# A change to a kernel

A Trainium2 kernel in raw Bass. Each change is traced through the code before it is run; then its result is given, and at the end why.

## The inputs

From the reference program:

~~~python
D_MODEL = 1024
BATCH = 1
SEQ = 1024
DEPTH = 1
GRID_W = 64
CTX_LEN = 256
HEAD_DIM = 64
A_HEADS = 4
A_KV_HEADS = 2
A_WIDTH = A_HEADS * HEAD_DIM
A_KV_WIDTH = A_KV_HEADS * HEAD_DIM
HY_WIDTH = 256
HY_ORDER = 2
HY_IN = (HY_ORDER + 1) * HY_WIDTH
HY_BANDS = 16
HY_EMB_DIM = 1 + 2 * HY_BANDS
HY_HIDDEN = 64
HY_FILTER_CH = 2 * HY_ORDER * HY_WIDTH
HY_FAST_DECAY = 0.3
HY_SLOW_DECAY = 1.5
HY_TARGET = 1e-2
D_HEADS = 4
D_VALUE_DIM = 2 * HEAD_DIM
D_WIDTH = D_HEADS * D_VALUE_DIM
D_QK_WIDTH = D_HEADS * 2 * HEAD_DIM
MIX_WIDTH = A_WIDTH + HY_WIDTH + D_WIDTH
IN_SPLITS = (A_WIDTH, A_WIDTH + A_KV_WIDTH, A_WIDTH + 2 * A_KV_WIDTH, A_WIDTH + 2 * A_KV_WIDTH + HY_IN, A_WIDTH + 2 * A_KV_WIDTH + HY_IN + D_QK_WIDTH, A_WIDTH + 2 * A_KV_WIDTH + HY_IN + 2 * D_QK_WIDTH)
IN_WIDTH = A_WIDTH + 2 * A_KV_WIDTH + HY_IN + 2 * D_QK_WIDTH + D_WIDTH
D_FF = 2816
ROPE_THETA = 10000.0
Q_BLOCK = 128
EPS = 1e-6
BLK = 128
NEG_INF = -1e30
SWA_WINDOW = 128
A_Q_HEADS = 4
def setup_inputs(seed=0):
    out = dict(first_inputs(seed))
    for name, value in second_inputs(seed + 1).items():
        if name != "x":
            out[name + "_2"] = value
    return out
def setup_inputs(seed=0):
    import zlib
    import numpy as np
    out = dict(_drawn_inputs(seed))
    spreads = {}
    factors = {'norm1_g': 7.293,
     'norm2_g': 5.349,
     'qn_a': 8.0,
     'kn_a': 8.0,
     'qn_d': 8.0,
     'kn_d': 8.0,
     'lam_q1': 8.0,
     'lam_k1': 8.0,
     'lam_q2': 8.0,
     'lam_k2': 8.0,
     'hy_conv_b': 3.788,
     'hy_fb3': 4.727,
     'hy_freq': 8.0,
     'g_out': 5.864,
     'ffn_conv_b': 8.0,
     'sinks_2': 64.0,
     'rel_bias_2': 7.745,
     'mla_q_norm_2': 8.0,
     'mla_kv_norm_2': 8.0,
     'b_route_group_2': 27.206,
     'b_route_expert_2': 21.636}
    for name, (base, spread) in spreads.items():
        noise = np.random.default_rng([zlib.crc32(name.encode()), seed]).standard_normal(out[name].shape)
        drawn = base * np.exp(spread * noise) if base else spread * noise
        out[name] = jnp.asarray(drawn.astype(out[name].dtype))
    for name, factor in factors.items():
        out[name] = (out[name] * factor).astype(out[name].dtype)
    return out
~~~

## The kernel

This version passes the check below. Parts that the changes do not touch are left out, as marked.

~~~python
import numpy as np
import concourse.bass as bass
from concourse import mybir
F32 = mybir.dt.float32
U32 = mybir.dt.uint32
ALU = mybir.AluOpType
ACT = mybir.ActivationFunctionType
AX = mybir.AxisListType
MUL, ADD, SUB, MAX = ALU.mult, ALU.add, ALU.subtract, ALU.max
T = 1024
EPS = 1e-6
MAGIC = 12582912.0
# ... lines 13 to 19 left out
CCOLS = [("ident", 128), ("ones", 128), ("o1024", 128), ("o256", 128), ("o128", 128), ("blk64", 128),
# ... lines 21 to 48 left out
    def step(self, *events):
        self.n += 1
        self.newest = (self.sem, self.n)
        for event in events:
            self.at[event] = self.newest
        return self.sem, 1
    def last(self):
        return self.newest
    def wait_ge(self, sem, n):
        if self.passed.get(sem.name, 0) < n:
            self.passed[sem.name] = n
            self.e.wait_ge(sem, n)
class Turns:
    def __init__(self, nc, engine, name, n):
        self.engine, self.sems, self.counts, self.i = engine, [nc.alloc_semaphore(f"{name}{k}") for k in range(n)], [0] * n, 0
# ... lines 64 to 66 left out
    def turn(self, *events):
        i = self.i
        self.i = (i + 1) % len(self.sems)
        self.counts[i] += 16
        for event in events:
            self.engine.at[event] = (self.sems[i], self.counts[i])
        return self.sems[i], 16
def emit(at, programs):
    asks, told = [[p, next(p, None)] for p in programs], {}
    while any(a[1] is not None for a in asks):
        went = False
        for a in asks:
            while a[1] is not None and a[1] in at:
# ... lines 80 to 89 left out
def build(nc, X, out):
    arena = nc.alloc_sbuf_tensor("arena", [128, TOTAL], F32)
    psum = nc.alloc_psum_tensor("ps", [128, 8, 512], F32)
    vt, st, gt, dma = nc.vector, nc.scalar, nc.gpsimd, nc.sync
    at = {}
    V, A, G, P, S = (Engine(nc, e, n, at) for e, n in ((vt, "dve"), (st, "act"), (gt, "pool"), (nc.tensor, "pe"), (dma, "sp")))
    LD = Turns(nc, S, "sp_dma", 12)
    GD = Turns(nc, G, "gather", 16)
    def sb(off, n, p0=0, p1=128):
        assert off + n <= TOTAL
        return arena[p0:p1, off:off + n]
# ... lines 101 to 103 left out
    def par(name, i=None, p0=0, p1=128):
        o, n = PO[name]
        return sb(M_P + o, n, p0, p1) if i is None else sb(M_P + o + i, 1, p0, p1)
# ... lines 107 to 109 left out
    def bk(b, n=512, p0=0, p1=128, off=0):
        return psum[p0:p1, b, off:off + n]
    mm, turn, ident = nc.tensor.matmul, nc.tensor.transpose, con("ident")
# ... lines 113 to 118 left out
    held, bank = {b: [] for b in range(8)}, {}
    def claim(*banks):
        for b in banks:
            for event in held[b]:
                P.wait_ge(*(yield event))
            held[b] = []
    def ring(ids):
        i = 0
        while True:
            yield ids[i % len(ids)]
            i += 1
# ... lines 130 to 191 left out
        held[b] = [("modc", i)]
    def act_mod_row(i):
        A.wait_ge(*(yield ("modr", i)))
        st.activation(sb(MROW + i * 256, 256), bk(MBANK[i], 256), ACT.Copy).then_inc(*A.step(("modc", i)))
# ... lines 196 to 204 left out
        held[5] = held[6] = [("mod", 7)]
# ... lines 206 to 212 left out
        held[7] = [("mod", i)]
# ... lines 214 to 239 left out
        st.activation(y, y, ACT.Exp, scale=-0.5).then_inc(*A.step(done))
# ... lines 241 to 254 left out
        held[b] = [("nx", q)]
    def dve_mean_square(q):
        src, c0, n, width, parts = norms0[q]
# ... lines 258 to 262 left out
    def dve_normalise(q):
        src, c0, n, width, parts = norms0[q]
# ... lines 265 to 268 left out
        for k in (0, 1, 3, 4, 6, 7):
            xx = sb(src + k * width + c0, n)
            vt.tensor_tensor(xx, xx, sb(RS0[q], n), MUL).then_inc(*V.step(("normed", q)))
    def pool_normalise(q):
        src, c0, n, width, parts = norms0[q]
        G.wait_ge(*(yield ("nr", q)))
        for k in (2, 5):
            xx = sb(src + k * width + c0, n)
# ... lines 277 to 293 left out
    def act_spectrum(tag, prev, b0):
        A.wait_ge(*(yield ("split",) + prev if prev else ("kesum", 1)))
        A.wait_ge(*(yield ("odd",) + tag))
        st.activation(sb(FW3, 1024).rearrange("p (a b) -> p a b", a=2), psum[:, b0 + 2:b0 + 4, :], ACT.Copy).then_inc(*A.step(("oddcopy",) + tag))
# ... lines 298 to 348 left out
        held[0] = held[1] = [("sine", 1)]
# ... lines 350 to 354 left out
        held[2] = held[3] = [("sine", 2)]
# ... lines 356 to 377 left out
        held[7] = [("rn",)]
# ... lines 379 to 392 left out
    def pe_kodd(k):
        n = nth["co"][k]
        P.wait_ge(*wready(n))
        for v in range(4):
            yield from claim(v)
            for i, j in enumerate((2, 3, 6, 7)):
# ... lines 399 to 402 left out
    def act_keven(k):
# ... lines 404 to 406 left out
        st.activation(sb(FW3, 1024).rearrange("p (a b) -> p a b", a=2), psum[:, 1:4:2, :], ACT.Copy).then_inc(*A.step(("kecopy", k)))
    def dve_keven(k):
# ... lines 409 to 411 left out
        for sign, op in enumerate((ADD, SUB)):
# ... lines 413 to 500 left out
    def act_squares(q, k0, k1):
        src, c0, n, width, parts = norms0[q]
        for k in range(k0, k1):
# ... lines 504 to 506 left out
            st.activation(sb(SQ0 + k % 2 * 512, n), sb(src + k * width + c0, n), ACT.Square).then_inc(*A.step(("square", q, k)))
    def act_front():
# ... lines 509 to 512 left out
        st.activation(scp[:, :, 0:2], sc, ACT.Copy).then_inc(*A.step(("silup",)))
# ... lines 514 to 522 left out
        st.activation(sb(H1, 1024, 0, 64), sb(A1, 1024, 0, 64), ACT.Sin).then_inc(*A.step(("h2",)))
# ... lines 524 to 555 left out
    def pe_hy_turn(f):
        cw = sb(CWS[f], 1024).rearrange("p (s r) -> p r s", r=4)
        P.wait_ge(*(yield ("conv3", f)))
        for e in range(2):
            b = hybank(f) + e
            yield from claim(b)
            for s in range(4):
                ins = turn(bk(b, 128, off=s * 128), cw[:, 2 * e + s // 2, s % 2 * 128:s % 2 * 128 + 128], ident)
            ins.then_inc(*P.step(("hyturn", f, e)))
            held[b] = [("hytok", f, e)]
    def act_hy_turn(f):
        for e in range(2):
            A.wait_ge(*(yield ("hyturn", f, e)))
            st.activation(vx[:, f // 2, 4 * e:4 * e + 4, (f % 2) * 128:(f % 2) * 128 + 128],
                          bk(hybank(f) + e).rearrange("p (a c) -> p a c", a=4), ACT.Copy).then_inc(*A.step(("hytok", f, e)))
# ... lines 571 to 573 left out
    def pe_conv(o):
# ... lines 575 to 581 left out
        else:
            for f in (4, 5):
                yield from pe_hy_turn(f)
            for i in range(2):
                yield from pe_job(i)
        for k in range(2):
            if o and k:
                yield from pe_job(2)
# ... lines 590 to 652 left out
        held[b] = held[b + 1] = [("hycopy", f)]
# ... lines 654 to 668 left out
    def act_hy_copy(f):
# ... lines 670 to 673 left out
        st.activation(sb(CVS[f] + 1, 1024).rearrange("p (a b) -> p a b", a=2), psum[:, b:b + 2, :], ACT.Copy).then_inc(*A.step(("hycopy", f)))
# ... lines 675 to 730 left out
    jobs = []
    for name, ch, half, g, qdst, kdst in (
# ... lines 733 to 736 left out
        if kdst is not None:
            jobs.append(("k", w, half * 128, g, -1, 256, kdst))
        for c0 in (0, 512):
            jobs.append(("k", w, half * 128, g, c0, 512, (qdst if kdst is None else kdst + 256) + c0))
    jobs[7:7] = [("v", nth["win_a"][1], 128, j, 0, 128, VA + j * 128) for j in range(10)]
    jobs += [("v", nth["win_d"][4 + h], 0, j, 0, 256, VD + j * 512 + 256 * h) for h in range(2) for j in range(10)]
    NJ = len(jobs)
    final = {job[1]: i for i, job in enumerate(jobs)}
    qk = [i for i in range(NJ) if jobs[i][0] == "k"]
    turn_of = {i: n for n, i in enumerate(qk)}
    def is_qk(i):
        return 0 <= i < NJ and i in turn_of
    def is_rope(i):
        return is_qk(i) and jobs[i][4] >= 0
    mod_at = [8, 11, 14, 17, 22, 27, 32, 36, 38, 40, 42, 44, 46, 48, 50, 52]
    roped = [i for i in qk if is_rope(i)]
    rope_turn = {i: u for u, i in enumerate(roped)}
    SWAP = [p ^ 1 for p in range(32)]
    LN0 = SC + 1024
    NRM = SC + 3072
    ROT = [SC + 2560, SC + 4608]
    def sp_qkv():
        yield from sp_weights(nth["win_a"][0], nth["win_d"][0])
        S.wait_ge(*(yield ("convd", 1, 1)))
        LD.ready()
        dma.dma_start(out=sb(ROPE, 2048), in_=X["rope"]).then_inc(*LD.turn(("rope",)))
        yield from sp_weights(nth["win_d"][0], nth["win_d"][2])
        n = nth["win_d"][2]
        for i in range(8, 24):
            if i > 9:
                S.wait_ge(*(yield ("macc", i - 2)))
            dma.dma_start(out=sb(late_buffer(i), 2048), in_=X["wmod"][i]).then_inc(lmod[i % 2], 16)
            if i in (9, 12, 13, 14, 15, 17):
# ... lines 770 to 778 stand in the diff
            if kind == "k":
                x = sb(HC + k * 256, size) if c0 < 0 else sb(HT + k * 1024 + c0, size)
                ins = mm(bk(b, size), sb(wat(n) + k * 256 + col, 128), x, k == 0, k == 7)
            else:
                x = sb(HC + k * 256 + g * 128, 128) if g < 2 else sb(HT + k * 1024 + (g - 2) * 128, 128)
                ins = mm(bk(b, size), x, sb(wat(n) + k * 256 + col, size), k == 0, k == 7)
# ... lines 785 to 796 stand in the diff
                b = next(sumb)
                yield from claim(b)
                P.wait_ge(*(yield ("qsq", i - 1)))
                bank[("qss", i - 1)] = b
                mm(bk(b, size), con("blk64"), sb(SC + t % 2 * 512, size), True, True).then_inc(*P.step(("qss", i - 1)))
                held[b] = [("qx", i - 1)]
            if i - 4 in mod_at:
                yield from pe_mod_sum(8 + mod_at.index(i - 4))
        yield from claim(7)
        P.wait_ge(*(yield ("lamq",)))
        mm(bk(7, 2), con("ones", 0, 64), sb(M_S + 120, 2, 0, 64), True, True).then_inc(*P.step(("lamp",)))
        held[7] = [("lame",)]
# ... lines 809 to 815 stand in the diff
                if kind == "v":
                    if dst >= late_buffer(15):
                        A.wait_ge(*(yield ("macc", 15)))
                    st.activation(sb(dst, size), bk(b, size), ACT.Copy).then_inc(*A.step(("qv", i)))
                else:
                    t = turn_of[i]
                    if t > 1:
                        A.wait_ge(*(yield ("qss", qk[t - 2])))
                    st.activation(sb(SC + t % 2 * 512, size), bk(b, size), ACT.Square).then_inc(*A.step(("qsq", i)))
            if is_qk(i - 1):
                t, size = turn_of[i - 1], jobs[i - 1][5]
                y = sb(LN0 + t % 2 * 512, size)
                A.wait_ge(*(yield ("qss", i - 1)))
                if t > 1:
                    A.wait_ge(*(yield ("qn", qk[t - 2])))
                st.activation(y, bk(bank[("qss", i - 1)], size), ACT.Ln, bias=con("eps")).then_inc(*A.step())
                adone()
# ... lines 833 to 835 left out
    def dve_qkv():
# ... lines 837 to 839 left out
        for i in range(NJ + 3):
            if is_qk(i - 1):
                kind, n, col, g, c0, size, dst = jobs[i - 1]
                t = turn_of[i - 1]
                w, y = sb(SC + 2048, size), sb(LN0 + t % 2 * 512, size)
                V.wait_ge(*(yield ("qe", i - 1)))
                vdone()
                vt.scalar_tensor_tensor(w, bk(bank[("qss", i - 1)], size), EPS, y, ADD, MUL).then_inc(*V.step(("qx", i - 1)))
# ... lines 848 to 852 left out
                if is_rope(i - 1):
                    u = rope_turn[i - 1]
                    N, r = sb(NRM + u % 2 * 512, size), sb(ROT[u % 2], size)
                    if u > 1:
                        V.wait_ge(*(yield ("qk", roped[u - 2])))
                    vt.scalar_tensor_tensor(N, bk(bank[("proj", i - 1)], size), par(g, 0), y, MUL, MUL).then_inc(*V.step(("qn", i - 1)))
# ... lines 859 to 861 left out
                    vt.tensor_tensor(r, r, sb(ROPE + 1024 + c0, size), MUL).then_inc(*V.step(("qr", i - 1)))
                else:
                    vt.scalar_tensor_tensor(sb(dst, size), bk(bank[("proj", i - 1)], size), par(g, 0), y, MUL, MUL).then_inc(*V.step(("qn", i - 1)))
# ... lines 865 to 876 left out
    def pool_qkv():
        G.wait_ge(*(yield ("rope",)))
        for i in range(NJ):
            if is_rope(i):
                c0, size, dst = jobs[i][4:7]
                u = rope_turn[i]
                N, r = sb(NRM + u % 2 * 512, size), sb(ROT[u % 2], size)
                G.wait_ge(*(yield ("qs", i)))
                gt.tensor_tensor(N, N, sb(ROPE + c0, size), MUL).then_inc(*G.step())
                gdone()
                G.wait_ge(*(yield ("qr", i)))
                gt.tensor_tensor(sb(dst, size), N, r, ADD).then_inc(*G.step(("qk", i)))
# ... lines 889 to 899 left out
    NU = len(units)
    sides = [(i, j) for i in range(NU) for j in range(2 if units[i][0] == "a" else 1)]
    side_of = {s: n for n, s in enumerate(sides)}
    groups = ((0, 256), (256, 256), (512, 128), (640, 128), (768, 128), (896, 128))
    def grouped(i):
        return i is not None and 0 <= i < NU and units[i][0] == "a"
    def probt(i, j, off, n):
        return sb(PTS[side_of[i, j] % 4] + off, n)
    def prob(i, j, n=1280):
        return sb(P0 + i % 3 * 2560 + j * 1280, n)
    def stat(i, name, n=1):
        return sb(ST + i % 6 * 8 + ("bias0", "bias1", "sum0", "sum1", "rec0", "rec1", "mix").index(name), n)
    def scores(j):
        return psum[:, 3 * j:3 * j + 3, :].rearrange("p a b -> p (a b)")[:, 0:1280]
    def norm_step(i):
        return divmod(i - 8, 6) if i > 7 else (0, -1)
    def pe_scores(i):
        kind, qt, h = units[i]
        q, key = (QA, KA) if kind == "a" else (QD, KD + h * 1280)
        yield from claim(*range(6))
        for c, n in ((0, 512), (512, 512), (1024, 256)):
            for j in range(2):
                ins = mm(bk(3 * j + c // 512, n), sb(q + h * 1024 + qt * 128, 128, 64 * j, 64 * j + 64), sb(key + c, n, 64 * j, 64 * j + 64), True, True)
                if c == 1024:
                    ins.then_inc(*P.step(("score", i, j)))
        for b in range(6):
            held[b] = [("cmax", i, b // 3)]
# ... lines 927 to 939 stand in the diff
        yield from claim(b)
        for j in range(2 if kind == "a" else 1):
            P.wait_ge(*(yield ("pt", i, j, 2)))
        for k in range(10):
            if kind == "a":
                for j in range(2):
                    ins = mm(bk(b, 128, 64 * j, 64 * j + 64), sb(VA + k * 128 + 64 * j, 64), probt(i, j, k * 128, 128), k == 0, k == 9)
            else:
                ins = mm(bk(b, 128), probt(i, 0, k * 128, 128), sb(VD + k * 512 + h * 128, 128), k == 0, k == 9)
        bank[("val", i)] = b
        ins.then_inc(*P.step(("val", i)))
        held[b] = [("yt4", i) if kind == "a" else ("y", i)]
    def pe_back(i, ttb):
        b = next(ttb)
        yield from claim(b)
        P.wait_ge(*(yield ("yt4", i)))
        bank[("back", i)] = b
        turn(bk(b, 128), sb(YA, 128), ident).then_inc(*P.step(("back", i)))
        held[b] = [("y", i)]
    def pe_features(qt, ttb):
        y = YTK + qt % 2 * 1024
        P.wait_ge(*(yield ("yn", qt)))
        for h2 in range(2):
            b = next(ttb)
            yield from claim(b)
            for k in range(4):
                ins = turn(bk(b, 128, off=k * 128), sb(y + (4 * h2 + k) * 128, 128), ident)
            bank[("feat", qt, h2)] = b
            ins.then_inc(*P.step(("feat", qt, h2)))
            held[b] = [("yt", qt, h2)]
# ... lines 970 to 988 stand in the diff
        x = side_of[i, j]
        for g in range(3):
            n = min(4, 10 - 4 * g) * 128
# ... lines 992 to 998 stand in the diff
            if grouped(q):
                A.wait_ge(*(yield ("back", q)))
                break
        st.activation(sb(YA, 128), bk(bank[("val", i)], 128), ACT.Copy).then_inc(*A.step(("yt4", i)))
    def act_exp(i):
        for j in range(2):
            A.wait_ge(*(yield ("cmax", i, j)))
            st.activation(prob(i, j), prob(i, j), ACT.Exp, bias=stat(i, f"bias{j}"), scale=-1.0,
                          accum_out=stat(i, f"sum{j}")).then_inc(*A.step(("exp", i, j)))
    def act_norm(qt, k):
        y, ss = YTK + qt % 2 * 1024, SSQ + qt % 2 * 8
        if k == 1:
            A.wait_ge(*(yield ("yin", qt)))
            for g, (c, n) in enumerate(groups):
                adone()
                st.activation(sb(BIG + 28672, n), sb(y + c, n), ACT.Square, accum_out=sb(ss + g, 1)).then_inc(*A.step(("yss", qt)))
        if k == 3:
            yield from act_rsqrt(sb(ss, 6), sb(EJ, 6), ("yx", qt), ("ye", qt))
        if k == 5:
            for h2 in range(2):
                A.wait_ge(*(yield ("feat", qt, h2)))
                b = bank[("feat", qt, h2)]
                for k in range(4):
                    f = 4 * h2 + k
                    to = sb(YT + f * 1024 + qt * 128, 128)
                    if f in (2, 3):
                        to = sb(YT + f * 1024, 1024).rearrange("p (s r) -> p r s", r=4)[:, qt // 2, qt % 2 * 128:qt % 2 * 128 + 128]
                    st.activation(to, bk(b, 128, off=k * 128), ACT.Copy, scale=par("gout", f)).then_inc(*A.step(("yt", qt, h2)))
    def act_attention():
# ... lines 1028 to 1039 stand in the diff
    def dve_cmax(i):
        for j in range(2):
            V.wait_ge(*(yield ("score", i, j)))
            if (i - 3, j) in side_of:
                V.wait_ge(*(yield ("turn", i - 3, j, 2)))
            vt.tensor_scalar(prob(i, j), scores(j), -SCALE, None, MUL, ALU.min, accum_out=stat(i, f"bias{j}")).then_inc(*V.step(("cmax", i, j)))
    def dve_combine(i):
        V.wait_ge(*(yield ("exp", i, 1)))
        vt.reciprocal(stat(i, "rec0", 2), stat(i, "sum0", 2)).then_inc(*V.step())
        if units[i][0] == "d":
            vdone()
            vt.scalar_tensor_tensor(stat(i, "mix"), stat(i, "sum0"), stat(i, "rec1"), NLAM, MUL, MUL).then_inc(*V.step())
            vdone()
            vt.scalar_tensor_tensor(prob(i, 0), prob(i, 1), stat(i, "mix"), prob(i, 0), MUL, ADD).then_inc(*V.step(("comb", i)))
    def dve_values(i):
        kind, qt, h = units[i]
        y = YTK + qt % 2 * 1024
        if qt > 1:
            V.wait_ge(*(yield ("feat", qt - 2, 1)))
        if kind == "a":
# ... lines 1060 to 1065 left out
    def dve_norm(qt, k):
# ... lines 1067 to 1076 left out
        if k == 4:
# ... lines 1078 to 1082 left out
            for g, (c, n) in enumerate(groups):
                vt.tensor_scalar(sb(y + c, n), sb(y + c, n), sb(ss + g, 1), None, MUL).then_inc(*V.step(("yn", qt)))
    def dve_attention():
        for i in range(NU + 3):
            if i < NU:
                yield from dve_cmax(i)
            if 0 < i <= NU:
                yield from dve_combine(i - 1)
            if i > 2 and not grouped(i - 3):
                yield from dve_values(i - 3)
            if grouped(i - 4):
                yield from dve_values(i - 4)
            yield from dve_norm(*norm_step(i))
        for k in range(norm_step(NU + 2)[1] + 1 if norm_step(NU + 2)[0] == 7 else 0, 6):
# ... lines 1097 to 1111 left out
    def sp_ffn():
        S.wait_ge(*(yield ("val", NU - 1)))
# ... lines 1114 to 1137 left out
        yield from claim(6 + tc)
        P.wait_ge(*(yield ("rsum", tc, 6)))
        mm(bk(6 + tc), con("o1024"), sb(SQSUM + tc * 512, 512), True, False)
        P.wait_ge(*(yield ("rsq", tc, 7)))
        mm(bk(6 + tc), con("o1024"), sb(SQ + 512, 512), False, True).then_inc(*P.step(("rss", tc)))
        held[6 + tc] = [("rx", tc)]
    def pe_wout():
        banks = ring(range(6))
        for i, (tc, f) in enumerate(halves):
            P.wait_ge(*(yield ("yt", 7 if tc else 6, 1)))
            n = nth["wout"][4 * tc + f // 2]
            b = next(banks)
            yield from claim(b)
            P.wait_ge(*wready(n))
            for k in range(8):
                ins = mm(bk(b), sb(wat(n) + k * 256 + f % 2 * 128, 128), sb(YT + k * 1024 + tc * 512, 512), k == 0, k == 7)
            bank[("wout", tc, f)] = b
            ins.then_inc(*P.step(("wout", tc, f), *([("w", n)] if f % 2 else [])))
            held[b] = [("xadd", tc, f)]
            if i == 1:
                yield from pe_features(7, ring([6, 7]))
            if i == 8:
                yield from pe_wout_sum(0)
        yield from pe_wout_sum(1)
    def dve_square_sum(tc, f):
        V.wait_ge(*(yield ("rsq", tc, f)))
        vdone()
        acc = sb(SQSUM + tc * 512, 512)
        vt.tensor_tensor(acc, acc, sb(SQ + f % 2 * 512, 512), ADD).then_inc(*V.step(("rsum", tc, f)))
    def dve_wout():
        for tc in range(2):
            for f in range(8):
                xx = sb(XT + f * 1024 + tc * 512, 512)
                V.wait_ge(*(yield ("xres", f)))
                V.wait_ge(*(yield ("wout", tc, f)))
                vt.scalar_tensor_tensor(xx, bk(bank[("wout", tc, f)]), modv[:, 2, f, 0:1], xx, MUL, ADD).then_inc(*V.step(("xadd", tc, f)))
                if f > 1:
                    yield from dve_square_sum(tc, f - 1)
            r = R + tc * 1536
            if tc:
                yield from dve_weight_sums(0)
# ... lines 1179 to 1186 left out
    def act_wout():
        for tc in range(2):
            for f in range(8):
# ... lines 1190 to 1192 left out
                elif tc and f == 1:
# ... lines 1194 to 1205 left out
    def pe_product(f, i):
# ... lines 1207 to 1216 left out
        elif i not in (1, 2):
# ... lines 1218 to 1225 left out
        held[b] = [(frees, f)]
# ... lines 1227 to 1236 left out
    def act_glu():
        for f in range(22):
# ... lines 1239 to 1242 left out
            st.activation(sb(CV + 1, 512), bk(bank[("gp", f, 1)]), ACT.Copy).then_inc(*A.step(("p1c", f)))
# ... lines 1244 to 1311 left out
    dslot = {t: i for i, t in enumerate(dtiles)}
# ... lines 1313 to 1318 left out
    def pe_down_product(p, i, banks):
# ... lines 1320 to 1325 left out
        b = next(banks)
# ... lines 1327 to 1332 left out
        elif ready:
# ... lines 1334 to 1346 left out
        held[b] = [("dfree", p, i)]
    def pe_down():
        banks = ring(range(8))
# ... lines 1350 to 1352 left out
    def dve_down_tile(t):
        kind, p, k = t
# ... lines 1355 to 1358 left out
        if kind == "t3":
# ... lines 1360 to 1387 left out
    def dve_down():
# ... lines 1389 to 1395 left out
        for p in range(4):
            yield from dve_down_sums(p)
            if p == 0:
                vdone()
                for _ in range(5):
                    yield from dve_down_tile(next(tiles))
# ... lines 1402 to 1408 left out
            for i in (7, 4):
                for k in range(11):
                    t = next(tiles, None)
# ... lines 1412 to 1427 left out
    def view1(off, j, n=1, p0=0, p1=128):
        return sb(off + j * 128, 128 * n, p0, p1)
    def view4(off, j, n=1, p0=0, p1=128):
        return sb(off, 1024, p0, p1).rearrange("p (l d) -> p d l", d=4)[:, j // 2, j % 2 * 128:(j % 2 + n) * 128]
    def view8(off, j, n=1, p0=0, p1=128):
# ... lines 1433 to 1448 left out
    newest = {n: (ty, i) for ty in range(4) for i, (n, *_) in enumerate(steps_of(ty))}
# ... lines 1450 to 1485 left out
    def pe_bproj(ty, i, banks):
        n, kind, col, size, tile, dst = steps_of(ty)[i]
        b = next(banks)
# ... lines 1489 to 1492 left out
        for k in range(8):
            w, x = wat(n) + k * 256 + col, XT + k * 1024
            if kind == "f":
                ins = mm(bk(b), sb(w, 128), sb(x + tile * 512, 512), k == 0, k == 7)
            else:
                ins = mm(bk(b, size), views[ty](x, tile), sb(w, size), k == 0, k == 7)
        bank[("bproj", ty, i)] = b
        ins.then_inc(*P.step(("bproj", ty, i), *([("w", n)] if newest[n] == (ty, i) else [])))
        held[b] = [("bin", ty, i)]
    def act_bproj(ty, i):
        n, kind, col, size, tile, dst = steps_of(ty)[i]
        if i % 2:
            A.wait_ge(*(yield ("bproj", ty, i)))
            st.activation(sb(dst, size), bk(bank[("bproj", ty, i)], size), ACT.Copy).then_inc(*A.step(("bin", ty, i)))
    def dve_bproj(ty, i):
        n, kind, col, size, tile, dst = steps_of(ty)[i]
        if i % 2 == 0:
            V.wait_ge(*(yield ("bproj", ty, i)))
            vt.tensor_copy(sb(dst, size), bk(bank[("bproj", ty, i)], size)).then_inc(*V.step(("bin", ty, i)))
# ... lines 1512 to 1518 left out
        held[6] = held[7] = [("flipped", ty)]
# ... lines 1520 to 1522 left out
    def pe_bscore(ty, j, banks):
# ... lines 1524 to 1526 left out
        c0, n = (128, 128) if one else (0, 256)
        bs = [next(banks), next(banks)]
# ... lines 1529 to 1531 left out
        for t in range(2):
            for r in range(2):
                rows = 64 * r, 64 * r + 64
                ko = area + 2048 + (0 if ty == 0 else t * 1024)
                ins = mm(bk(bs[r], n, off=t * 256 + c0), views[ty](area + t * 1024, j, 1, *rows), views[ty](ko, j - (nk - 1), nk, *rows), True, True)
        bank[("bscore", ty, j)] = bs[0]
        ins.then_inc(*P.step(("bscore", ty, j)))
        held[bs[0]] = held[bs[1]] = [("biased", ty, j)]
    def pe_bturn(ty, j):
        x, one = (8 * ty + j) % 3, first(ty, j)
        nk, c0 = (1, 128) if one else (2, 0)
        P.wait_ge(*(yield ("bsoft", ty, j)))
        for g in range(nk):
            yield from claim(4)
            for q in range(4):
                h, kb = divmod(4 * g + q, nk)
                ins = turn(bk(4, 128, off=q * 128), sb(SS + x * 1024 + h * 256 + c0 + kb * 128, 128), ident)
# ... lines 1549 to 1561 left out
        held[5] = [("bvals", ty, j)]
    def pe_band():
        side, sbk = ring([6, 7]), ring([0, 1, 2, 3])
# ... lines 1565 to 1585 left out
    def act_bsoft(ty, j):
        one = first(ty, j)
        i, (c0, n) = 8 * ty + j, (128, 128) if one else (0, 256)
        s = BST + i % 4 * 24
        A.wait_ge(*(yield ("bmax", ty, j)))
        for h in range(4):
            sh = sb(SS + i % 3 * 1024 + h * 256 + c0, n)
            total = sb(s + 8 + h, 1) if ty == 0 else sb(OG + ((ty - 1) * 8 + j) * 264 + h * 66 + 64, 1)
            st.activation(sh, sh, ACT.Exp, bias=sb(s + 4 + h, 1), accum_out=total).then_inc(*A.step(("bsoft", ty, j)))
    def act_bturn(ty, j):
# ... lines 1596 to 1602 left out
        st.activation(sb(PB, 512), bk(4), ACT.Copy).then_inc(*A.step(("pb", ty, j, 0)))
    def act_band():
        for ty in range(4):
            A.wait_ge(*(yield ("bline", ty)))
            st.activation(sb(LN + ty * 384, 384, 0, 4), bk(ty, 384, 0, 4), ACT.Copy).then_inc(*A.step(("line", ty)))
# ... lines 1608 to 1617 left out
    def dve_bsoft(ty, j):
        i, area, one = 8 * ty + j, AR[ty % 2], first(ty, j)
        c0 = 128 if one else 0
        s = sb(SS + i % 3 * 1024, 1024).rearrange("p (h k) -> p h k", h=4)[:, :, c0:256]
        bias = sb(area + 6144, 1024).rearrange("p (h k) -> p h k", h=4)[:, :, c0:256]
# ... lines 1623 to 1627 left out
        ps = psum[:, b:b + 2, :].rearrange("p a (h k) -> p (a h) k", h=2)[:, :, c0:256]
        vt.scalar_tensor_tensor(s, ps, 0.125, bias, MUL, ADD).then_inc(*V.step(("biased", ty, j)))
        vdone()
        st = BST + i % 4 * 24
# ... lines 1632 to 1773 left out
    def pe_low(i, tc, banks):
        c, col, dst = lowrank[i]
        n, b = nth["w2c"][c], next(banks)
        yield from claim(b)
        P.wait_ge(*wready(n))
        for k in range(8):
            ins = mm(bk(b), sb(wat(n) + k * 256 + col, 128), sb(XT + k * 1024 + tc * 512, 512), k == 0, k == 7)
        bank[("low", i, tc)] = b
        ins.then_inc(*P.step(("low", i, tc), *([("w", n)] if i == 1 else [])))
        held[b] = [("lowc", i, tc)]
    def pe_kr(tc, banks):
        n, b = nth["w2c"][1], next(banks)
# ... lines 1786 to 1793 left out
        held[b] = [("krpc", tc)]
    def pe_krsum(tc, banks):
        n, b = nth["w2c"][1], next(banks)
# ... lines 1797 to 1802 left out
        held[b] = [("kr", tc, "read")]
    def pe_lowsum(i, banks):
        _, tiles, gain, ones, sq, r = rms[i]
        bs = next(banks), next(banks)
# ... lines 1807 to 1814 left out
        held[bs[0]] = held[bs[1]] = [("mx", i)]
# ... lines 1816 to 1827 left out
    def pe_mv(j, banks):
        n, b = nth["wukv"][0], next(banks)
# ... lines 1830 to 1832 left out
        held[b] = [("mvc", j)]
    def act_low(i, tc):
        A.wait_ge(*(yield ("low", i, tc)))
        st.activation(sb(lowrank[i][2] + tc * 512, 512), bk(bank[("low", i, tc)]), ACT.Copy).then_inc(*A.step(("lowc", i, tc)))
    def act_kr(tc):
        A.wait_ge(*(yield ("krp", tc)))
        st.activation(sb(KRS + tc * 512, 512), bk(bank[("krp", tc)]), ACT.Copy).then_inc(*A.step(("krpc", tc)))
    def act_lowsquare(i):
        _, tiles, gain, ones, sq, r = rms[i]
        adone()
        for t, off in enumerate(tiles):
# ... lines 1844 to 1863 left out
    def act_mv(j):
        A.wait_ge(*(yield ("mv", j)))
        st.activation(sb(VH + j * 512, 512), bk(bank[("mv", j)]), ACT.Copy).then_inc(*A.step(("mvc", j)))
# ... lines 1867 to 1882 left out
    def dve_lownorm(i):
# ... lines 1884 to 1888 left out
        for t, off in enumerate(tiles):
# ... lines 1890 to 1903 left out
    def pe_qrope(hh, tc, banks):
        n, b = nth["wuq"][0], next(banks)
# ... lines 1906 to 1910 left out
        held[b] = [("qr", hh, tc, "read")]
    def pe_mk(hh, p, tc, banks):
        n, b = nth["wukv"][0], next(banks)
# ... lines 1914 to 1917 left out
        held[b] = [("mkc", hh, p, tc)]
    def pe_mq(hh, p, tc, banks):
        n, b = nth["wuq"][0], next(banks)
# ... lines 1921 to 1925 left out
        held[b] = [("mqc", hh, p, tc)]
    parts = [(p, tc) for p in range(2) for tc in range(2)]
    def pe_head(hh, i, banks):
        if i < 2:
            yield from pe_qrope(hh, i, banks)
        elif i % 2 == 0:
# ... lines 1932 to 1934 left out
    def act_half(event, off, done):
        A.wait_ge(*(yield event))
        for j in range(2):
            rows = 64 * j, 64 * j + 64
            st.activation(sb(off + j * 1024, 512, *rows), bk(bank[event], 512, *rows), ACT.Copy).then_inc(*A.step(done))
# ... lines 1940 to 1955 left out
        hh, p, qt = pairs[m // 2]
# ... lines 1957 to 1964 left out
    def pe_mvals(u, banks):
        hh, p, qt = pairs[u]
        b = next(banks)
# ... lines 1968 to 1976 left out
        held[b] = [("myt", u)]
    def pe_mback(u, banks):
        b = next(banks)
# ... lines 1980 to 1982 left out
        turn(bk(b, 128), sb(YT2 + u % 2 * 128, 128), ident).then_inc(*P.step(("mback", u)))
        held[b] = [("mo", u)]
    def pe_mturn(m, banks):
        qt = pairs[m // 2][2]
        P.wait_ge(*(yield ("mexp", m)))
        for g in range(1 + qt // 4):
            b = next(banks)
            yield from claim(b)
            for k in range(4 * g, min(qt + 1, 4 * g + 4)):
                ins = turn(bk(b, 128, off=k % 4 * 128), mprob(m, k * 128, 128), ident)
# ... lines 1993 to 2011 left out
    def pe_mla():
        banks, mt, mo = ring(range(8)), ring([4, 5]), ring([6, 7])
# ... lines 2014 to 2020 left out
        banks = ring([b for b in range(8) if b not in ropes])
# ... lines 2022 to 2030 left out
        low = ring(range(4))
# ... lines 2032 to 2039 left out
    def act_mturn(m):
# ... lines 2041 to 2044 left out
        st.activation(mprobt(m, 0, n), bk(bank[("mturn", m, 0)], n), ACT.Copy).then_inc(*A.step(("mpt", m, 0)))
# ... lines 2046 to 2048 left out
        st.activation(mprob(m, 0, n), mprob(m, 0, n), ACT.Exp, bias=mstat(m, "bias"), scale=-1.0, accum_out=mstat(m, "sum")).then_inc(*A.step(("mexp", m)))
    def act_myt(u):
# ... lines 2051 to 2053 left out
        st.activation(sb(YT2 + u % 2 * 128, 128), bk(bank[("mval", u)], 128), ACT.Copy).then_inc(*A.step(("myt", u)))
# ... lines 2055 to 2086 left out
        qt = pairs[m // 2][2]
# ... lines 2088 to 2094 left out
        hh, p, qt = pairs[u]
# ... lines 2096 to 2126 left out
    def pe_tofeat(banks):
        P.wait_ge(*(yield ("mo", NU2 - 1)))
        for j in range(8):
            for h2 in range(2):
                b = next(banks)
                yield from claim(b)
                for k in range(4):
                    ins = turn(bk(b, 128, off=k * 128), sb(OT + j * 1024 + (4 * h2 + k) * 128, 128), ident)
# ... lines 2135 to 2140 left out
    def act_tofeat():
        for j in range(8):
            A.wait_ge(*(yield ("of", j, 1)))
            st.activation(*ofeat(j, 1), ACT.Copy).then_inc(*A.step(("ofc", j, 1)))
# ... lines 2145 to 2163 left out
        held[6] = [("lnx", 0)]
    def pe_wout2():
        banks = ring(range(6))
        yield from pe_tofeat(ring(range(8)))
        for event in (("ofc", 7, 0), ("ofc", 7, 1)):
            P.wait_ge(*(yield event))
        for tc in range(2):
            for f in range(8):
                n = nth["wout2"][4 * tc + f // 2]
                b = next(banks)
# ... lines 2174 to 2198 left out
        held[7] = [("rb2",)]
    def pe_variance_logits(banks):
        b = next(banks)
# ... lines 2202 to 2213 left out
        held[b] = [("lt", 1)]
        held[6] = [("lnx", 1)]
# ... lines 2216 to 2332 left out
    ge, pg, pen, ed, g1, g2 = w3(4), w3(1), w3(4), w3(1), w3(1), w3(1)
# ... lines 2334 to 2349 left out
    g1f, g2f = g1.rearrange("p j u -> p (j u)"), g2.rearrange("p j u -> p (j u)")
    def pe_tokens(j, banks):
        P.wait_ge(*(yield ("ln", j // 4, 7)))
        for h2 in range(2):
            b = next(banks)
            yield from claim(b)
            for k in range(4):
                ins = turn(bk(b, 128, off=k * 128), sb(XT + (4 * h2 + k) * 1024 + j * 128, 128), ident)
# ... lines 2358 to 2360 left out
    def act_tokens(j):
        for h2 in range(2):
            A.wait_ge(*(yield ("xt", j, h2)))
            st.activation(sb(XK + j * 1024 + h2 * 512, 512), bk(bank[("xt", j, h2)]), ACT.Copy).then_inc(*A.step(("xk", j, h2)))
# ... lines 2365 to 2393 left out
        held[b] = [("lt", tc)]
    def pe_turn_logits(tc, b):
        yield from claim(b)
        P.wait_ge(*(yield ("lt", tc)))
        for j in range(4):
            ins = turn(bk(b, 36, off=36 * j), sb(LT + tc * 512 + j * 128, 128, 0, 36), con("ident", 0, 36)[:, 0:36])
        bank[("lgt", tc)] = b
        ins.then_inc(*P.step(("lgt", tc)))
        held[b] = [("lg", tc)]
    def pe_route():
        banks = ring(range(6))
# ... lines 2405 to 2408 left out
        b = next(banks)
# ... lines 2410 to 2414 left out
        held[b] = [("rank",)]
        for j in range(4, 8):
            yield from pe_tokens(j, banks)
        b = next(banks)
# ... lines 2419 to 2425 left out
        held[b] = [("slots",)]
        b = next(banks)
# ... lines 2428 to 2431 left out
        held[b] = [("widx",)]
# ... lines 2433 to 2501 left out
    def dve_gates_half(tc):
        gees, pgs, eds, g1s, g2s = (half(a, tc) for a in (ge, pg, ed, g1, g2))
# ... lines 2504 to 2525 left out
    def dve_place():
        V.wait_ge(*(yield ("cumrank",)))
        b = bank["rank"]
        vt.tensor_scalar(nb, bk(b, 32, off=256), 1 / 64, 31.5 / 64, MUL, ADD).then_inc(*V.step())
# ... lines 2530 to 2545 left out
        for q, oh in enumerate((oh1, oh2)):
# ... lines 2547 to 2579 left out
        vt.tensor_tensor(owner, frank, con("ident")[:, 0:32], MUL).then_inc(*V.step())
# ... lines 2581 to 2587 left out
        vt.tensor_scalar(bdiag, con("ident")[:, 0:NBLK], bcol, 128.0, MUL, MUL).then_inc(*V.step(("bdiag",)))
# ... lines 2589 to 2655 left out
    def pe_ex(i):
        for h2 in range(2):
            yield from claim(h2)
            P.wait_ge(*(yield ("xg", i)))
            for k in range(4):
                ins = turn(bk(h2, 128, off=k * 128), sb(XG + i % 2 * 1024 + (4 * h2 + k) * 128, 128), ident)
            ins.then_inc(*P.step(("ex", i, h2)))
            held[h2] = [("xb", i, h2)]
    def pe_egu(i):
# ... lines 2665 to 2670 left out
        for k in range(8):
            for side, w in enumerate((OWN_GU[i % 3], GUEST_GU[i % 2])):
# ... lines 2673 to 2675 left out
        held[b] = [("eh", i)]
    def pe_eht(i):
# ... lines 2678 to 2680 left out
        for k in range(2):
            ins = turn(bk(b, 128, off=k * 128), sb(HB + i % 2 * 256 + k * 128, 128), ident)
        ins.then_inc(*P.step(("eht", i)))
        held[b] = [("ehc", i)]
    def pe_edn(i):
# ... lines 2686 to 2688 left out
        for h2 in range(2):
            yield from claim(6 + h2)
            for k in range(2):
                for side, w in enumerate((OWN_DN[i % 3], GUEST_DN[i % 2])):
# ... lines 2693 to 2707 left out
    def act_guest_dn(i):
# ... lines 2709 to 2714 left out
        st.activation(sb(GUEST_DN[i % 2], 2048), sb(OWN_DN[i % 3], 2048), ACT.Copy).then_inc(*A.step(("cd", i)))
    def act_experts():
        for i in range(NBLK + 2):
            if i < NBLK:
# ... lines 2719 to 2721 left out
                st.activation(sb(XB + i % 2 * 1024 + 512, 512), bk(1), ACT.Copy).then_inc(*A.step(("xb", i, 1)))
# ... lines 2723 to 2728 left out
            if i >= 2:
# ... lines 2730 to 2732 left out
                st.activation(sb(YB + i % 2 * 1024 + 512, 512), bk(7), ACT.Copy).then_inc(*A.step(("eyc", i - 2, 1)))
# ... lines 2734 to 2738 left out
    def dve_experts():
        for j in range(8):
            V.wait_ge(*(yield ("xd", j)))
        for i in range(NBLK + 2):
# ... lines 2743 to 2757 left out
            if i >= NBLK - 1 and i < NBLK + 1:
                V.wait_ge(*(yield ("egu", NBLK - 3)))
                for j in range(4 * (i - NBLK + 1), 4 * (i - NBLK + 1) + 4):
                    for q, gf in enumerate((g1f, g2f)):
                        vt.tensor_scalar(sb(DIAG + (2 * j + q) * 128, 128), ident, gf[:, j:j + 1], None, MUL).then_inc(*V.step(("diag", j)))
# ... lines 2763 to 2800 left out
    def pe_fsum(j, first, rest):
        b = 2 * (j % 4)
        if first:
            yield from claim(b, b + 1)
            P.wait_ge(*(yield ("diag", j)))
            for h2 in range(2):
                mm(bk(b + h2), ident, sb(XK + j * 1024 + h2 * 512, 512), True, False).then_inc(*P.step())
# ... lines 2808 to 2970 left out
def _constants():
# ... lines 2972 to 2978 left out
    put("ident", np.eye(128))
# ... lines 2980 to 3012 left out
    for s, m in enumerate((np.cos(ang), np.sin(ang) * np.where(np.arange(512) < 256, 1, -1))):
        co[:, :, :, s] = m.reshape(4, 128, 2, 2, 128).transpose(3, 1, 2, 0, 4)
    for r in range(4):
        ang = (np.pi / 2048) * (((2 * k[None] + 1) * (4 * k[:, None] + r)) % 4096)
        for s, m in enumerate((np.cos(ang), np.sin(ang))):
# ... lines 3018 to 3033 left out
    for ty, (dil, mx) in enumerate(((1, 127), (1, 128), (4, 128), (8, 128))):
# ... lines 3035 to 3040 left out
def _layout(I):
    I = {k: np.asarray(v) for k, v in I.items()}
# ... lines 3043 to 3077 left out
    b0, c0 = 512, 512 + 2304
    bcols = np.concatenate([pl(b0 + q * 768 + g * 256, (0, 1, 2, 3) if q == 2 else (0, 2, 1, 3)) for g in range(3) for q in range(3)])
    w2c = np.concatenate([w2[:, c0:], np.zeros((1024, 96), f)], axis=1)
# ... lines 3081 to 3107 left out
def kernel(**inputs):
# ... lines 3109 to 3113 left out
    for name, a in _layout(inputs).items():
        arrays[f"in_{name}_dram"] = a
        X[name] = nc.dram_tensor(f"in_{name}_dram", a.shape, _mybir.dt.from_np(a.dtype), kind="ExternalInput").ap()
    out = nc.dram_tensor("out_0_dram", (T, 1024), F32, kind="ExternalOutput").ap()
# ... lines 3118 to 3120 left out
~~~

## The check

Each version is built for the chip and then run in the instruction-level simulator with its race detector on. The run must end, and the outputs must be finite and agree with the reference within bounds. A version can fail by a data race, a semaphore race, a deadlock, NaN or inf, wrong values, a read of memory that it has not written, or a refusal by the build. The simulator fills memory that was never written with NaN and refuses most reads of bytes that still belong to an earlier tile.

## Change 1, to the kernel above

~~~diff
--- before.py
+++ after.py
@@ -770,9 +770,9 @@
                 yield from sp_weights(n, n + 1)
                 n += 1
     projb = ring([0, 1, 2, 3, 6])
-    def pe_job(i):
+    def pe_job(i, b=None):
         kind, n, col, g, c0, size, dst = jobs[i]
-        b = next(projb)
+        b = next(projb) if b is None else b
         yield from claim(b)
         P.wait_ge(*wready(n))
         for k in range(8):
@@ -785,12 +785,13 @@
         bank[("proj", i)] = b
         ins.then_inc(*P.step(("proj", i), *([("w", n)] if final[n] == i else [])))
         held[b] = [("qn", i) if kind == "k" else ("qv", i)]
+    LATE = (NJ - 2, NJ - 1)
     def pe_qkv():
         sumb = ring([4, 5])
         yield from pe_job(3)
         P.wait_ge(*(yield ("hc",)))
         for i in range(NJ + 3):
-            if 3 < i < NJ:
+            if 3 < i < NJ and i not in LATE:
                 yield from pe_job(i)
             if is_qk(i - 1):
                 t, size = turn_of[i - 1], jobs[i - 1][5]
@@ -809,7 +810,7 @@
     def act_qkv():
         A.wait_ge(*(yield ("convd", 1, 1)))
         for i in range(NJ + 1):
-            if i < NJ:
+            if i < NJ and i not in LATE:
                 kind, n, col, g, c0, size, dst = jobs[i]
                 A.wait_ge(*(yield ("proj", i)))
                 b = bank[("proj", i)]
@@ -927,13 +928,17 @@
     def pe_turn(i, j, ttb):
         P.wait_ge(*(yield ("exp", i, 1) if units[i][0] == "a" else ("comb", i)))
         for g in range(3):
-            b = next(ttb)
-            yield from claim(b)
+            x = side_of[i, j]
+            b = next(ttb) if g < 2 else 2 + 3 * (x % 2)
+            if g < 2:
+                yield from claim(b)
+                held[b] = [("pt", i, j, g)]
+            elif x > 1:
+                P.wait_ge(*(yield ("pt",) + sides[x - 2] + (2,)))
             for k in range(4 * g, min(10, 4 * g + 4)):
-                ins = turn(bk(b, 128, off=k % 4 * 128), prob(i, j)[:, k * 128:k * 128 + 128], ident)
+                ins = turn(bk(b, 128, off=(k % 4 + 2 * (g == 2)) * 128), prob(i, j)[:, k * 128:k * 128 + 128], ident)
             bank[("turn", i, j, g)] = b
             ins.then_inc(*P.step(("turn", i, j, g)))
-            held[b] = [("pt", i, j, g)]
     def pe_values(i, ttb):
         kind, qt, h = units[i]
         b = next(ttb)
@@ -970,19 +975,23 @@
     def pe_attention():
         ttb = ring([6, 7])
         P.wait_ge(*(yield ("lam",)))
-        P.wait_ge(*(yield ("qv", NJ - 1)))
+        P.wait_ge(*(yield ("qv", LATE[0] - 1)))
         P.wait_ge(*(yield ("qk", roped[-1])))
         for i in range(NU + 3):
             if i < NU:
                 yield from pe_scores(i)
+            if i < 2:
+                yield from pe_job(LATE[i], next(ttb))
+            if i == 5:
+                P.wait_ge(*(yield ("qv", LATE[1])))
             if 2 <= i < NU + 2:
                 yield from pe_turn(i - 2, 0, ttb)
+            if grouped(i - 2):
+                yield from pe_turn(i - 2, 1, ttb)
             if i > 2:
                 yield from pe_values(i - 3, ttb)
             if grouped(i - 4):
                 yield from pe_back(i - 4, ttb)
-            if grouped(i - 2):
-                yield from pe_turn(i - 2, 1, ttb)
             if norm_step(i)[1] == 5:
                 yield from pe_features(norm_step(i)[0], ttb)
     def act_turn(i, j):
@@ -992,7 +1001,7 @@
             A.wait_ge(*(yield ("turn", i, j, g)))
             if g == 0 and x > 3:
                 A.wait_ge(*(yield ("val", sides[x - 4][0])))
-            st.activation(probt(i, j, g * 512, n), bk(bank[("turn", i, j, g)], n), ACT.Copy).then_inc(*A.step(("pt", i, j, g)))
+            st.activation(probt(i, j, g * 512, n), bk(bank[("turn", i, j, g)], n, off=256 * (g == 2)), ACT.Copy).then_inc(*A.step(("pt", i, j, g)))
     def act_yt4(i):
         A.wait_ge(*(yield ("val", i)))
         for q in range(i - 1, i - 3, -1):
@@ -1028,12 +1037,16 @@
         for i in range(NU + 3):
             if 2 <= i < NU + 2:
                 yield from act_turn(i - 2, 0)
+            if grouped(i - 2):
+                yield from act_turn(i - 2, 1)
             if i < NU:
                 yield from act_exp(i)
+            if i < 2:
+                kind, n, col, g, c0, size, dst = jobs[LATE[i]]
+                A.wait_ge(*(yield ("proj", LATE[i])))
+                st.activation(sb(dst, size), bk(bank[("proj", LATE[i])], size), ACT.Copy).then_inc(*A.step(("qv", LATE[i])))
             if grouped(i - 3):
                 yield from act_yt4(i - 3)
-            if grouped(i - 2):
-                yield from act_turn(i - 2, 1)
             yield from act_norm(*norm_step(i))
         for k in range(norm_step(NU + 2)[1] + 1 if norm_step(NU + 2)[0] == 7 else 0, 6):
             yield from act_norm(7, k)
~~~

### Trace

1. Hunks in order.
- `pe_job` takes an optional bank `b`.
- `LATE` is the last two jobs, "v" jobs with h=1, j=8,9, size 256, into `VD + j*512 + 256`; `pe_qkv` skips them.
- `act_qkv` skips them.
- `pe_turn`: group g=2 moves from ring [6,7] to bank `2 + 3*(x%2)`, columns 256..511, without `claim` or `held`; it waits on `pt` of side x-2.
- `pe_attention`: entry wait becomes `("qv", NJ-3)`; LATE jobs run at i=0,1 in ring banks; wait on `("qv", NJ-1)` at i=5; `pe_turn(i-2, 1)` moves ahead of `pe_values`.
- `act_turn` reads group 2 at offset 256.
- `act_attention`: `act_turn(i-2, 1)` moves ahead of `act_exp`; LATE copies at i=0,1.

2. Offsets of group 2. k runs 8, 9; `k % 4 + 2` gives 2, 3, so columns 256..383 and 384..511. `act_turn` has n = min(4, 2)*128 = 256 at off 256. Writer and reader agree, inside the 512 columns.

3. Who else uses banks 2 and 5? `pe_scores` writes `bk(3*j + c//512, n)` with c=1024, n=256: bank 2 (j=0) and bank 5 (j=1), columns 0..255. `dve_cmax` reads `scores(j)`, 1280 columns, which ends in those same columns. The bytes are disjoint from the turn's 256..511, but the bank and all four quadrants are shared. The Trainium skill, "PSUM — Partial Sum Buffer", states that two different engines on one bank and quadrant collide even at disjoint columns, reads against reads included. So each pair of engines on banks 2 and 5 needs an order.

4. PE turn write against the VectorE read. At trip i PE issues `pe_scores(i)`, then `pe_turn(i-2, 0)`. The turn waits on `("exp", i-2, 1)` or `("comb", i-2)`. `dve_attention` issues cmax(i-2), combine(i-3), ..., cmax(i-1), combine(i-2), ..., cmax(i). So `("comb", i-2)` lies before cmax(i). The `claim(*range(6))` in `pe_scores(i)` covers cmax(i-1). Does anything in the turn wait for cmax(i)? For g<2, `claim(b)` waits on `pt`, `yt4`, `y`, `yt`, or `qv` events of banks 6, 7. For g=2 the only wait is `("pt",) + sides[x-2] + (2,)`.
In the other direction, `dve_cmax(i)` waits `("score", i, j)` and `("turn", i-3, j, 2)`, an earlier turn than i-2.

5. First trip with a turn, i=2. Side (0,0), x=0, bank 2, and `x > 1` is false, so g=2 has no wait of its own. Claims for g=0,1 take banks 6, 7, held by `("qv", LATE[0])` and `("qv", LATE[1])`, ScalarE events of trips 0 and 1; the latter follows `act_exp(1)`, which waits cmax(1), not cmax(2). `("exp", 0, 1)` or `("comb", 0)` also precede cmax(2). Meanwhile cmax(2,0) needs only `("score", 2, 0)`; `(-1, j)` is not in `side_of`. PE runs scores(2), ten transposes, the last two into bank 2, while VectorE reads banks 0..2 for j=0 over 1280 elements, about 1.4 µs. No semaphore joins them. A bank conflict on bank 2 is unordered here whatever the unit's kind.

6. Middle trip. For a "d" unit, x advances by one per unit and the bank alternates 2, 5. The wait on `pt` of side x-2 is a ScalarE turn copy of trip i-2 or i-1, which precedes that trip's `act_exp`; it implies nothing about cmax(i). A claim of 6 or 7 held by `("y", i-4)` is from VectorE trip i-1, again before cmax(i). The same gap recurs on every trip up to NU-1. Trips NU and NU+1 have no scores, so their turns write alone.

7. ScalarE read against VectorE read. At trip i, `act_turn(i-2, ·)` reads bank 2 or 5 after `("turn", i-2, j, 2)`, and comes before `act_exp(i)`, whose wait on `("cmax", i, j)` is the first order with cmax(i). So the group-2 copy and cmax(i) overlap on one bank: a second conflict, read against read.

8. ScalarE read against the next scores. `pe_scores(i+1)` claims only `("cmax", i, b//3)`, since `held` is no longer set for group 2. ScalarE's copy `("pt", i-2, j, 2)` is waited for by `pe_values(i-2)`, which comes in trip i+1 after `pe_scores(i+1)`. So the score matmul into bank 2 or 5 is unordered with that copy: a third conflict. Its `first_mm` clears bits, not data, so columns 256..511 survive; scores and transposes do not accumulate across each other.

9. Byte-level reuse of columns 256..511. Sides x and x-2 share a bank; the `pt` wait of x-2 closes the overwrite. For x=0,1 earlier users of banks 2 and 5 (proj ring, `sumb`) were claimed by `pe_scores(0)`.

10. LATE jobs. `pe_job(LATE[i], next(ttb))` claims 6, then 7 (held by `("lame",)`), waits `wready(n)`, reads HT. The copy waits `("proj", LATE[i])` and `held[b] = [("qv", i)]` protects the bank. The dropped `("macc", 15)` wait was passed by earlier jobs if needed: ScalarE already ran job NJ-3, with dst `VD + 7*512 + 256`; whether that dst is at or above `late_buffer(15)` is not printed. Whether attention buffers (P0, PTS, YTK, ST) overlay HT or the weight slot is also left out. The first reader of those VD columns is `pe_values` with k=8,9 and h=2,3; the wait at i=5 precedes `pe_values(2)`; `pe_values(0)` and `(1)` depend on the unit order, which is not printed.

11. Deadlock from the reorder? PE trip 0: scores(0), job; ScalarE: exp(0) needs cmax(0), then `proj`; both satisfiable. PE trip i: turn(i-2,0), turn(i-2,1), values(i-3); ScalarE copies in the same order. Ring claims in turn(i-2,1) wait on copies of (i-2,0), already ahead on ScalarE. The `("val", sides[x-4][0])` wait for side (i-2,1) among grouped units names unit i-4, issued in trip i-1; if unit i-3 is "d", x-4 is older still. A claim held by `("yt4", i-4)` is ScalarE trip i-1; `("y", i-5)` after `pe_back` is VectorE trip i-1, needing only combine(i-2) and exp(i-2). The g=2 wait on x-2 for side (i-2,0) names a side of unit i-3 or i-4, an earlier trip. No cycle appears.

12. Operands: transposes write fp32 PSUM from PE, ScalarE copies PSUM to SBUF; both legal, no new space.

13. Weighing. The unordered PE write into bank 2 against `dve_cmax(2)` at trip i=2 is structural and repeats every trip; the ScalarE conflicts of steps 7 and 8 follow it. The bytes are disjoint, so a detector that tracks only bytes would pass, provided the unprinted overlays of step 10 hold. The check counts PSUM bank conflicts as data races, so the forecast is a data race on bank 2, first met at trip i=2.

Verdict before the run: it fails with a data race (chance of passing: 33 in 100).

### Result

The version failed with a data race.

~~~text
PsumBankConflict: PSUM bank conflict (core 0): DVE READ(ps) and the earlier PE WRITE(ps) both use PSUM bank 2, partitions 0-31, and nothing orders them: the earlier instruction is PE instruction #1004 and engine DVE is only synchronized with PE instructions through #993.
Prior Instruction I-2995 :  PE Matmult out=[dt.float32@ps_set+1408:[[4096, 128], [1, 128]]] in=[dt.float32@arena_set+16384:[[53202, 128], [1, 128]], dt.float32@arena_set+38954:[[53202, 128], [1, 128]]] start_tensor_calc=True stop_tensor_calc=True is_transpose=True tile_size=(128, 128) tile_position=(0, 0)  update:S[attention_pe]++1
Current Instruction I-2984 : DVE TensorScalarPtr wait:S[attention_pe]>=7 out=[dt.float32@arena_set+42922:[[53202, 128], [1, 1280]], dt.float32@arena_set+18362:[[53202, 128], [1, 1]]] in=[dt.float32@ps_set:[[4096, 128], [1, 1280]], -0.125] op0=AluOpType.mult reverse0=False op1=AluOpType.min reverse1=False apply_transpose=False is_tensor_scalar_addr=False is_scalar_tensor_tensor=False is_tensor_tensor_scan=False negate_second_output=False  update:S[attention_dve]++1
~~~

## Trying a fix

Step 5 found this: PE #1004, I-2995, is side (0, 0)'s last transpose (`ps_set+1408` is bank 2, column 384), and DVE's I-2984 is `cmax(2, 0)`, synchronized only through #993. Claiming and holding banks 2 and 5 also closes steps 7 and 8.

~~~diff
--- before.py
+++ after.py
@@ -931,9 +931,6 @@
             x = side_of[i, j]
             b = next(ttb) if g < 2 else 2 + 3 * (x % 2)
-            if g < 2:
-                yield from claim(b)
-                held[b] = [("pt", i, j, g)]
-            elif x > 1:
-                P.wait_ge(*(yield ("pt",) + sides[x - 2] + (2,)))
+            yield from claim(b)
+            held[b] = [("pt", i, j, g)]
             for k in range(4 * g, min(10, 4 * g + 4)):
                 ins = turn(bk(b, 128, off=(k % 4 + 2 * (g == 2)) * 128), prob(i, j)[:, k * 128:k * 128 + 128], ident)
~~~

The claim makes group 2 wait for `("cmax", i, b // 3)`, so transpose and copy follow VectorE's read; the new hold makes `pe_scores(i + 1)` wait for the copy. A cycle is the new risk, but `cmax(i)` needs only `pe_scores(i)` and earlier trips. The late jobs ran before the reported conflict without a complaint, though later overlays in left-out lines may still hide a fault. Passing is likely. Chance of passing: 87 in 100.

The patched version passed the check.

The run bears out the missing order on the score banks: with every group claimed and held, the check passes; the patched version was not run on a chip. The patch cures the fault and keeps the packing and the late jobs. It gives up the overlap of a group-2 transpose with the VectorE read of its bank. The conflicts of steps 7 and 8 were never reported, so the hold was not proven alone.

## Why change 1 failed

The deciding rule comes from the Trainium skill, "PSUM — Partial Sum Buffer": two engines on one bank and quadrant collide even at disjoint columns, so PSUM is guarded by bank, not by address. Before the change, turns used only the ring's banks 6 and 7, each behind `claim(b)`, and stayed off the score banks. On a chip, an overlap raises `PSUM_COLLISION` and corrupts reads (not run).

The trace in hindsight. Steps 3 to 5 decided it.

Step 6's "The same gap recurs on every trip" holds, though the step showed it for "d" units alone: for side j=1 of a grouped unit the claims wait `("pt", i-2, 0, 0)` and `("pt", i-2, 0, 1)`, which ScalarE issues before `act_exp(i)`, so they imply nothing about cmax(i). Step 8 is too wide for side 0 of a grouped unit: for i > 2 the claim in `pe_values(i-3)` waits `("pt", i-2, 1, 0)`, which follows side 0's group-2 copy on ScalarE, so that copy is ordered before the next scores. Step 11's "needing only combine(i-2) and exp(i-2)" is too narrow: VectorE also runs `cmax(i-1)` first, which waits for `pe_scores(i-1)`, and `dve_values` waits for `("feat", qt - 2, 1)` when `qt > 1`. Both come from earlier PE trips, so the conclusion of no cycle stands.

Step 13's doubt about a byte-only detector is settled: it tracks banks. Step 10 rested on left-out lines; the LATE jobs stand in the patched version, so the simulator accepted them.

To carry over. When a change packs a new PSUM output into the unused columns of a bank that another engine reads or writes in the same 32-partition quadrant, check for a semaphore order between every pair of engines on that bank and quadrant, in both directions; disjoint columns do not protect it.
